# A change to a kernel

A Trainium2 kernel in Tile for eight cores. Each change is traced through the code before it is run; then its result is given, and at the end why.

## The inputs

From the reference program:

~~~python
D_MODEL = 1024
BATCH = 1
SEQ = 128
DEPTH = 1
DEC_BATCH = 1
DEC_SEQ = 512
PAST_LEN = 128
GRID_W = 64
HEAD_DIM = 64
ATTN_DIM = D_MODEL // 2
N_HEADS = ATTN_DIM // HEAD_DIM
N_KV = 2
KV_GROUP = N_HEADS // N_KV
KV_DIM = N_KV * HEAD_DIM
CONV_DIM = D_MODEL - ATTN_DIM
CONV_WIDTH = 3
D_FF = -(-(8 * D_MODEL) // (3 * 256)) * 256
IN_DIM = ATTN_DIM + 2 * KV_DIM + 3 * CONV_DIM
ROT_PAIRS = HEAD_DIM // 4
ROPE_THETA = 10000.0
Q_BLOCK = 128
RMS_EPS = 1e-6
kernel_name = "hymba_diffusion_prefix_step"
_drawn_inputs = setup_float32
def setup_float32(seed: int = 0) -> dict:
    key = jax.random.key(0)
    ks = jax.random.split(key, 20)
    f = jnp.float32
    nrm = lambda k, shape, s: jax.random.normal(k, shape, f) * s
    return {
        "x_prompt": nrm(ks[0], (BATCH, SEQ, D_MODEL), 1.0),
        "x_sample": nrm(ks[1], (DEC_BATCH, DEC_SEQ, D_MODEL), 1.0),
        "c": nrm(ks[2], (DEC_BATCH, D_MODEL), 1.0),
        "cache_k": nrm(ks[3], (DEC_BATCH, DEPTH, PAST_LEN, N_KV, HEAD_DIM), 1.0),
        "cache_v": nrm(ks[4], (DEC_BATCH, DEPTH, PAST_LEN, N_KV, HEAD_DIM), 1.0),
        "c_ctx": nrm(ks[5], (D_MODEL,), 1.0),
        "norm_mix": 1.0 + nrm(ks[6], (DEPTH, D_MODEL), 0.02),
        "norm_ffn": 1.0 + nrm(ks[7], (DEPTH, D_MODEL), 0.02),
        "w_ada": nrm(ks[8], (DEPTH, D_MODEL, 6 * D_MODEL), 0.5 * D_MODEL ** -0.5),
        "b_ada": nrm(ks[9], (DEPTH, 6 * D_MODEL), 0.02),
        "w_in": nrm(ks[10], (DEPTH, D_MODEL, IN_DIM), D_MODEL ** -0.5),
        "q_norm": 1.0 + nrm(ks[11], (DEPTH, HEAD_DIM), 0.02),
        "k_norm": 1.0 + nrm(ks[12], (DEPTH, HEAD_DIM), 0.02),
        "conv_w": nrm(ks[13], (DEPTH, CONV_WIDTH, CONV_DIM), CONV_WIDTH ** -0.5),
        "attn_out_norm": 1.0 + nrm(ks[14], (DEPTH, ATTN_DIM), 0.02),
        "conv_out_norm": 1.0 + nrm(ks[15], (DEPTH, CONV_DIM), 0.02),
        "w_out": nrm(ks[16], (DEPTH, D_MODEL, D_MODEL), D_MODEL ** -0.5),
        "w_gate_up": nrm(ks[17], (DEPTH, D_MODEL, 2 * D_FF), D_MODEL ** -0.5),
        "w_down": nrm(ks[18], (DEPTH, D_FF, D_MODEL), D_FF ** -0.5),
    }
def setup_float32(seed=0):
    import zlib
    import numpy as np
    out = dict(_drawn_inputs(seed))
    spreads = {}
    factors = {'norm_mix': 2.856,
     'norm_ffn': 8.0,
     'q_norm': 8.0,
     'k_norm': 3.159,
     'attn_out_norm': 8.0,
     'conv_out_norm': 8.0}
    for name, (base, spread) in spreads.items():
        noise = np.random.default_rng([zlib.crc32(name.encode()), seed]).standard_normal(out[name].shape)
        drawn = base * np.exp(spread * noise) if base else spread * noise
        out[name] = __import__('jax').numpy.asarray(drawn.astype(out[name].dtype))
    for name, factor in factors.items():
        out[name] = (out[name] * factor).astype(out[name].dtype)
    return out
def setup_inputs():
    return {k: jnp.asarray(v).astype(jnp.bfloat16) for k, v in setup_float32(0).items()}
~~~

## The kernel

This version passes the check below. Parts that the changes do not touch are left out, as marked.

~~~python
import numpy as np
import ml_dtypes
import concourse.bass as bass
from concourse import mybir
BF = mybir.dt.bfloat16
F32 = mybir.dt.float32
AF = mybir.ActivationFunctionType
OP = mybir.AluOpType
AX = mybir.AxisListType
EPS = 1e-6
R8 = ("core_a", "core_b", "hbm")
def input_shard_spec():
    return {
        "c": (None, R8),
        "c_ctx": (R8,),
        "w_ada": (None, R8, None),
        "w_down": (None, R8, None),
        "conv_w": (None, None, R8),
        "cache_k": (None, None, None, "core_a", None),
        "cache_v": (None, None, None, "core_a", None),
    }
def _rope():
# ... lines 23 to 28 left out
    C = np.stack([c, c], axis=2).reshape(4, 128, 64).transpose(1, 0, 2)
    S = np.stack([-s, s], axis=2).reshape(4, 128, 64).transpose(1, 0, 2)
    return np.ascontiguousarray(np.stack([C, S], axis=1)).reshape(128, 512).astype(np.float32)
ID, BD, ON, SEL = 0, 128, 256, 384
NCONST = SEL + 64
# ... lines 34 to 43 left out
FT = [(0, 128), (128, 128), (256, 96)]
GRP = [(0, 0, 16), (1, 16, 32), (1, 48, 32)]
def kernel(tc, ins, outs):
    nc = tc.nc
    V, A, P, T, SY = nc.vector, nc.scalar, nc.gpsimd, nc.tensor, nc.sync
    d_const = nc.inline_tensor(_consts(), name="cst")
    d_rope = nc.inline_tensor(_rope(), name="ropet")
    with tc.sbuf_pool(name="sb", bufs=1) as sb, tc.psum_pool(name="ps", bufs=1) as pp:
        def t_(shape, name, dt=BF, tag=None):
            return sb.tile(shape, dt, name=name, tag=tag or name)
        def ps(shape, bank, dt=F32):
            return pp.tile(shape, dt, name=f"ps{bank}", tag=f"b{bank}")
        m1a = t_([128, 8, 32], "m1a", F32)
        m2a = t_([128, 8, 64], "m2a", F32)
        mg = [t_([128, 8, w], f"mg{i}") for i, (_, _, w) in enumerate(GRP)]
        h2r = [t_([128, 8, 8, w], f"h2r{i}") for i, (_, _, w) in enumerate(GRP)]
        rv = [t_([128, w // 16, 1024], f"rv{i}") for i, (_, _, w) in enumerate(GRP)]
        gall = t_([96, 8, 1024], "gall")
        shared = [m1a, m2a, *mg, *h2r, *rv, gall]
        with tc.collective(replica_groups=[list(range(8))], shared_outs=[s[:] for s in shared],
                           sems=16) as cc, tc.manual_schedule():
            sems = list(cc.sems)
            def send(dst, src, **kw):
                s = sems.pop(0)
                n = cc.remote_dma_broadcast_einops(dst, src, remote_sem=s, **kw)
                return lambda: cc.wait_inc(s, n, acquire=[dst])
            ct = t_([128, 2], "ct")
            cst = t_([128, NCONST], "cstt")
            vec = t_([56, 128], "vec")
            vec2 = t_([19, 128], "vec2")
            with nc.allow_non_contiguous_dma(reason="tiny column loads"):
                A.dma_start(out=ct[:, 0:1], in_=ins["c_ctx"][:].unsqueeze(1))
                A.dma_start(out=ct[:, 1:2], in_=ins["c"][0, :].unsqueeze(1))
            wa = t_([128, 2048], "wa", tag="sh1")
            x = t_([128, 5, 1024], "x")
            SY.dma_start(out=wa[:], in_=ins["w_ada"][0, :, 0:2048])
            A.dma_start(out=cst[:], in_=d_const[:])
            SY.dma_start(out=vec[0:48, :], in_=ins["b_ada"][0].rearrange("(a b) -> a b", b=128))
            SY.dma_start(out=vec[48:56, :], in_=ins["norm_mix"][0].rearrange("(a b) -> a b", b=128))
            A.preload_act_table_set("natural_log_exp_and_others")
            SY.dma_start(out=x[:, 0, :], in_=ins["x_prompt"][0])
            SY.dma_start(out=x[:, 1:3, :], in_=ins["x_sample"][0, 0:256].rearrange("(j p) n -> p j n", p=128))
            pid = SY.partition_id()
            grp = pid // 4
            win = ins["w_in"][0].rearrange("(k p) n -> p k n", p=128)
            wqkv = t_([128, 8, 3, 64], "wqkv")
            wkvo = t_([128, 8, 2, 64], "wkvo")
            wc = t_([128, 8, 3, 64], "wc")
            rtab = t_([128, 2, 4, 64], "rtab", F32)
            gk = t_([128, 2, 64], "gk")
            ck = t_([128, 64], "ck")
            vaug = t_([128, 6, 128], "vaug")
            xo = t_([80, 1024], "xo")
            wa2 = t_([128, 4096], "wa2")
            wo = t_([128, 8, 1024], "wo")
            wgu = t_([128, 8, 2, 352], "wgu")
            wg_d = ins["w_gate_up"][0].rearrange("(k p) n -> p k n", p=128)
            wd = t_([128, 3, 1024], "wd")
            kTa = t_([64, 6, 128], "kTa")
            qTa = t_([64, 5, 128], "qTa")
            def loads_0():
                SY.dma_start(out=x[:, 3:5, :], in_=ins["x_sample"][0, 256:512].rearrange("(j p) n -> p j n", p=128))
                SY.dma_start(out=wqkv[:, :, 0, :], in_=win[:, :, bass.ds(pid * 64, 64)])
                SY.dma_start(out=wqkv[:, :, 1, :], in_=win[:, :, bass.ds(grp * 64 + 512, 64)])
                SY.dma_start(out=wqkv[:, :, 2, :], in_=win[:, :, bass.ds(grp * 64 + 640, 64)])
            def loads_1():
                for t in range(3):
                    SY.dma_start(out=wc[:, :, t, :], in_=win[:, :, bass.ds(pid * 64 + (768 + 512 * t), 64)])
                SY.dma_start(out=rtab[:], in_=d_rope[:].rearrange("a (b c d) -> a b c d", b=2, c=4))
                SY.dma_start(out=gk[:, 0, :], in_=ins["q_norm"][0].partition_broadcast(128))
                SY.dma_start(out=gk[:, 1, :], in_=ins["k_norm"][0].partition_broadcast(128))
                SY.dma_start(out=vec2[0:8, :], in_=ins["norm_ffn"][0].rearrange("(a b) -> a b", b=128))
                SY.dma_start(out=vec2[8:16, 0:64], in_=ins["attn_out_norm"][0].rearrange("(a b) -> a b", b=64))
                SY.dma_start(out=vec2[8:16, 64:128], in_=ins["conv_out_norm"][0].rearrange("(a b) -> a b", b=64))
                SY.dma_start(out=vec2[16:19, 0:64], in_=ins["conv_w"][0])
                SY.dma_start(out=vec2[16:19, 64:128], in_=ins["conv_w"][0])
                SY.dma_start(out=ck[:], in_=ins["cache_k"][0, 0, :, 0, :])
                SY.dma_start(out=vaug[:, 4, 0:64], in_=ins["cache_v"][0, 0, :, 0, :])
                for q in range(2):
                    SY.dma_start(out=wa2[:, q * 2048:2048 + q * 2048], in_=ins["w_ada"][0, :, 2048 + q * 2048:4096 + q * 2048])
                SY.dma_start(out=wkvo[:, :, 0, :], in_=win[:, :, bass.ds(grp * -64 + 576, 64)])
                SY.dma_start(out=wkvo[:, :, 1, :], in_=win[:, :, bass.ds(grp * -64 + 704, 64)])
                SY.dma_start(out=xo[0:16, :], in_=ins["x_prompt"][0, bass.ds(pid * 16, 16), :])
                for h in range(2):
                    SY.dma_start(out=xo[16 + 32 * h:48 + 32 * h, :], in_=ins["x_sample"][0, bass.ds(pid * 32 + 256 * h, 32), :])
                SY.dma_start(out=wo[0:64], in_=ins["w_out"][0, 0:512, :].rearrange("(r p) n -> p r n", p=64))
                SY.dma_start(out=wo[64:128], in_=ins["w_out"][0, 512:1024, :].rearrange("(r p) n -> p r n", p=64))
            def loads_2():
                for t in range(2):
                    SY.dma_start(out=wgu[:, :, t, :], in_=wg_d[:, :, bass.ds(pid * 352 + 2816 * t, 352)])
            def loads_3():
                for f, (o, n) in enumerate(FT):
                    SY.dma_start(out=wd[0:n, f, :], in_=ins["w_down"][0, o:o + n, :])
# ... lines 137 to 141 left out
            ident = cst[:, ID:ID + 128]
            def keep_warm(n, bank):
                pt = ps([128, 512], bank)
                for _ in range(n):
                    T.matmul(pt[:], warm[:, 0:128], warm[:], start=True, stop=True)
            def rsqrt(out, src, tmp, scale=1.0):
                A.activation(tmp, src, AF.Ln, scale=scale, bias=eps[0:src.shape[0], :])
                A.activation(out, tmp, AF.Exp, scale=-0.5)
# ... lines 150 to 162 left out
            def ada_bias():
# ... lines 164 to 167 left out
                for o in (8, 32):
                    V.tensor_scalar(b8[:, o:o + 8], b8[:, o:o + 8], 0.125, None, OP.add)
            def ada_send(c0, n, recv, name, w, bank, gate=None):
                pt = ps([128, n, 4], bank)
                for j in range(n):
                    T.matmul(pt[:, j, :], w[:, j * 128:(j + 1) * 128], cs[:].rearrange("p a b -> p (a b)"), start=True, stop=True)
                if c0 == 0:
                    ada_bias()
                part = t_([128, n, 2], name + "p", F32)
                V.tensor_tensor(part[:], pt[:, :, 0:2], b8[:, c0:c0 + n].unsqueeze(2).to_broadcast([128, n, 2]), OP.add)
                V.tensor_tensor(part[:], pt[:, :, 2:4], part[:], OP.add)
                if gate is not None:
                    V.tensor_copy(gate, part[0:1, 0, 0:1])
                return send(recv[:], part[:].rearrange("p a b -> p (a b)"), repeat="R p c -> S p R c")
            def ada_recv(wait, n, recv, name):
                wait()
                m = t_([128, n, 2], name, F32)
                V.tensor_reduce(m[:].rearrange("p a b -> p (a b)"), recv[:].rearrange("p r c -> p c r"), AX.X, OP.add)
                return m
            w1 = ada_send(0, 16, m1a, "m1", wa, 6, gate=wc[0:1, 0, 0, 0:1])
            loads_0()
            loads_1()
            ssx = t_([128, 5], "ssx", F32)
            rx = t_([128, 2, 5], "rx", F32)
            dg = t_([128, 5, 128], "dg")
            jk = [t_([128, 1024], f"jk{i}", tag=("tcs", "tss")[i]) for i in range(2)]
            def xnorm(js):
                for j in js:
                    if j in (0, 1, 3):
                        A.activation(jk[0][:], x[:, j, :], AF.Square, accum_out=ssx[:, j:j + 1])
                    else:
                        V.scalar_tensor_tensor(jk[1][:], x[:, j, :], 1.0, x[:, j, :], OP.mult, OP.mult, accum_out=ssx[:, j:j + 1])
                s = slice(js[0], js[-1] + 1)
                rsqrt(rx[:, 0, s], ssx[:, s], rx[:, 1, s], scale=1.0 / 1024)
                for j in js:
                    V.tensor_scalar(dg[:, j, :], ident, rx[:, 0, j:j + 1], None, OP.mult)
            keep_warm(4, 0)
            xnorm([0])
            xnorm([1, 2])
            xnorm([3, 4])
            keep_warm(5, 0)
            m1 = ada_recv(w1, 16, m1a, "m1")
            sh1 = m1[:, 0:8, :]
            a1 = t_([128, 8, 2], "a1", F32)
            V.tensor_tensor(a1[:], m1[:, 8:16, :], nm.unsqueeze(2).to_broadcast([128, 8, 2]), OP.mult)
            def modulate(i, out, src, k, c):
                if i % 2:
                    A.activation(out, src, AF.Identity, bias=sh1[:, k, c:c + 1], scale=a1[:, k, c:c + 1])
                else:
                    V.tensor_scalar(out, src, a1[:, k, c:c + 1], sh1[:, k, c:c + 1], OP.mult, OP.add)
            hP = t_([128, 8, 128], "hP")
            hS = t_([128, 8, 512], "hS")
            for q in range(2):
                pt = ps([128, 4, 128], 6 + q)
                for k in range(4):
                    kk = q * 4 + k
                    T.matmul(pt[:, k, :], x[:, 0, kk * 128:(kk + 1) * 128], dg[:, 0, :], start=True, stop=True)
                for k in range(4):
                    modulate(k, hP[:, q * 4 + k, :], pt[:, k, :], q * 4 + k, 0)
            pP = ps([128, 448], 0)
            pcA = ps([128, 512], 3)
            pU = ps([128, 320], 4)
# ... lines 230 to 232 left out
            gks = t_([128, 2, 64], "gks", F32)
            def half(ap, h):
                r = ap.rearrange("p t (a h i) -> p t a h i", a=2, h=2)
                return r[:, :, :, h, :]
            for h in range(2):
                P.tensor_copy(half(gks[:], h), half(gkf[:], 1 - h))
            CT = t_([128, 4, 2, 64], "CT", F32)
            ST = t_([128, 4, 2, 64], "ST", F32)
            for t in range(2):
                P.tensor_tensor(CT[:, :, t, :], rtab[:, 0], gkf[:, t, :].unsqueeze(1).to_broadcast([128, 4, 64]), OP.mult)
                P.tensor_tensor(ST[:, :, t, :], rtab[:, 1], gks[:, t, :].unsqueeze(1).to_broadcast([128, 4, 64]), OP.mult)
            pq = pp.tile([128, 4, 256], F32, name="pq", tag="b12")
            catT = [t_([128, 8, w], f"catT{i}") for i, (_, _, w) in enumerate(GRP)]
            def conv_z(n, gc, u, name):
                gcs = t_([128, n], name + "g", F32)
                A.copy(gcs[64:128, :], gc)
                z = t_([128, n + 2], name + "z", F32)
                V.memset(z[64:128, 0:1], 0.0)
                V.memset(z[64:128, n + 1:n + 2], 0.0)
                q = n // 2
                for h in range(2):
                    V.tensor_tensor(z[64:128, 1 + q * h:1 + q * h + q], gcs[64:128, q * h:q * h + q], u[64 * h:64 * h + 64, :], OP.mult)
                y = t_([128, n], name + "y", F32)
                A.activation(y[64:128, :], z[64:128, 1:n + 1], AF.Copy, scale=vT2[64:128, 17:18])
                return z, y
            def conv_y(z, y, o, n, gb, dst):
                ys = y[64:128, o:o + n]
                V.scalar_tensor_tensor(ys, z[64:128, o:o + n], vT2[64:128, 16:17], ys, OP.mult, OP.add)
                V.scalar_tensor_tensor(ys, z[64:128, o + 2:o + n + 2], vT2[64:128, 18:19], ys, OP.mult, OP.add)
                V.tensor_tensor(dst[64:128], ys.rearrange("p (s u) -> p s u", s=8), gb.rearrange("p (s u) -> p s u", s=8), OP.mult)
            hts = []
            def trans(k):
                pt = ps([128, 512], 6 + k % 2)
                for j in range(4):
                    T.matmul(pt[:, j * 128:(j + 1) * 128], x[:, j + 1, k * 128:(k + 1) * 128], dg[:, j + 1, :], start=True, stop=True)
                modulate(k, hS[:, k, :], pt[:], k, 1)
            trans(0)
            for k in range(8):
                if k < 7:
                    trans(k + 1)
                if k == 6:
                    w2 = ada_send(16, 32, m2a, "m2", wa2, 5)
                w3 = wqkv[:, k].rearrange("p a b -> p (a b)")
# ... lines 276 to 304 left out
            pkt = ps([64, 6, 128], 6, BF)
            pqt = ps([64, 5, 128], 7, BF)
            T.transpose(pkt[:, 4, :], ck[:], ident)
            A.activation(sqs[:, :, 1, :], pqv[:, :, 1, :], AF.Square)
            V.tensor_reduce(ss[:, 1, :], sqs[:, :, 1, :], AX.X, OP.add)
            A.activation(sqs[:, :, 0, :], pqv[:, :, 0, :], AF.Square)
            rsqrt(rr[:, 0, 1], ss[:, 1], rr[:, 1, 1], scale=1.0 / 64)
            sqp = t_([128, 3, 64], "sqp", F32)
            ssp = t_([128, 3], "ssp", F32)
            rrp = t_([128, 2, 3], "rrp", F32)
            A.activation(sqp[:, 0:2, :].rearrange("p a b -> p (a b)"), pP[:, 0:128], AF.Square)
            def rope(a, sl):
                n = sl.stop - sl.start
                V.tensor_tensor(tcs[:, a, sl], pqv[:, sl, a, :], CT[:, sl, a, :], OP.mult)
                for h in range(2):
                    V.tensor_tensor(half(tss[:, a, sl], h), half(pqv[:, sl, a, :], 1 - h), half(ST[:, sl, a, :], h), OP.mult)
                V.tensor_tensor(tcs[:, a, sl], tcs[:, a, sl], tss[:, a, sl], OP.add)
                V.tensor_tensor(qkr[:, a, sl], tcs[:, a, sl], rr[:, 0, a, sl].unsqueeze(2).to_broadcast([128, n, 64]), OP.mult)
            rope(1, slice(0, 4))
            V.tensor_reduce(ss[:, 0, :], sqs[:, :, 0, :], AX.X, OP.add)
            rsqrt(rr[:, 0, 0], ss[:, 0], rr[:, 1, 0], scale=1.0 / 64)
            V.tensor_reduce(ssp[:, 0:2], sqp[:, 0:2], AX.X, OP.add)
            rsqrt(rrp[:, 0, 0:2], ssp[:, 0:2], rrp[:, 1, 0:2], scale=1.0 / 64)
            qkp = t_([128, 2, 64], "qkp")
            kvo = t_([128, 2, 2, 64], "kvo")
            A.copy(vT2[:], pvt[:])
            V.scalar_tensor_tensor(qkp[:, 1, :], pP[:, 64:128], rrp[:, 0, 1:2], gkf[:, 1, :], OP.mult, OP.mult)
            for j in range(4):
                T.transpose(pkt[:, j, :], qkr[:, 1, j, :], ident)
            T.transpose(pkt[:, 5, :], qkp[:, 1, :], ident)
            A.copy(kTa[:], pkt[:])
            rope(0, slice(0, 2))
            V.scalar_tensor_tensor(qkp[:, 0, :], pP[:, 0:64], rrp[:, 0, 0:1], gkf[:, 0, :], OP.mult, OP.mult)
            for j in range(2):
                T.transpose(pqt[:, j, :], qkr[:, 0, j, :], ident)
            T.transpose(pqt[:, 4, :], qkp[:, 0, :], ident)
            A.copy(qTa[:, 0:2, :], pqt[:, 0:2, :])
            A.copy(qTa[:, 4, :], pqt[:, 4, :])
            rope(0, slice(2, 4))
            for j in range(2, 4):
                T.transpose(pqt[:, j, :], qkr[:, 0, j, :], ident)
            A.copy(qTa[:, 2:4, :], pqt[:, 2:4, :])
            A.copy(vaug[:, 0:4, 0:64], pqv[:, :, 2, :])
            A.copy(vaug[:, 5, 0:64], pP[:, 128:192])
            sc = ps([128, 4, 128], 5)
            s01 = pp.tile([128, 2, 512], F32, name="s01", tag="b12")
            nmj = t_([128, 4, 2], "nmj", F32)
# ... lines 352 to 356 left out
            sj = [s01[:, 0, :], s01[:, 1, :], s2[:], s3[:]]
            def scores(j):
                T.matmul(sj[j], qTa[:, j, :], kTa[:, 0:4, :].rearrange("p a b -> p (a b)"), start=True, stop=True)
                T.matmul(sc[:, j, :], qTa[:, j, :], kTa[:, 4, :], start=True, stop=True, skip_group_check=True)
            def maxes(j):
                V.tensor_reduce(nmj[:, j, 0:1], sj[j], AX.X, OP.max, negate=True)
                V.tensor_reduce(nmj[:, j, 1:2], sc[:, j, :], AX.X, OP.max, negate=True)
                V.tensor_tensor(nmx[:, j:j + 1], nmj[:, j, 0:1], nmj[:, j, 1:2], OP.min)
            def pass2(h, s4, sl):
                q2 = qTa[:, 2 * h:2 * h + 2, :].rearrange("p a b -> p (a b)")
                for i in range(5):
                    T.matmul(s4[i], kTa[:, i, :], q2, start=(i % 2 == 0), stop=False, skip_group_check=True)
                for i in range(5):
                    for j in range(2):
                        jj = 2 * h + j
                        T.matmul(s4[i][:, j * 128:(j + 1) * 128], nmx[:, jj:jj + 1].to_broadcast([128, 128]), ident,
                                 start=False, stop=True, skip_group_check=True)
                for ap, i0, n in sl:
                    A.activation(pTj[:, h, i0:i0 + n, :], ap, AF.Exp)
            def values(h, po):
                for i in range(5):
                    T.matmul(po, vaug[:, i, :], pTj[:, h, i, :], start=(i == 0), stop=(i == 4), skip_group_check=True)
                A.activation(rec[:, h, 0, :], po[64:128], AF.Ln)
                A.activation(rec[:, h, 1, :], rec[:, h, 0, :], AF.Exp, scale=-1.0)
                V.tensor_tensor(catT[1 + h][0:64], po[0:64].rearrange("p (s u) -> p s u", s=8),
                                rec[:, h, 1, :].rearrange("p (s u) -> p s u", s=8), OP.mult)
            kvs = t_([128, 2, 64], "kvs", F32)
            zc, yc = conv_z(512, pcA[64:128, :], pU[:, 0:256], "cs")
            scores(0)
            scores(1)
            A.copy(kvs[:].rearrange("p a b -> p (a b)"), pP[:, 320:448])
            gpb = t_([64, 128], "gpb", F32)
            A.copy(gpb[:], pP[0:64, 192:320])
            zp, yp = conv_z(128, pP[64:128, 192:320], pU[:, 256:320], "cp")
            maxes(0)
            pa = ps([128, 4, 128], 0)
            T.matmul(pa[:, 0, :], qTa[:, 4, :], kTa[:, 5, :], start=True, stop=True)
            scores(2)
            scores(3)
            V.tensor_reduce(nmx[:, 4:5], pa[:, 0, :], AX.X, OP.max, negate=True)
            maxes(1)
            T.matmul(pa[:, 1, :], kTa[:, 5, :], qTa[:, 4, :], start=True, stop=False, skip_group_check=True)
            T.matmul(pa[:, 1, :], nmx[:, 4:5].to_broadcast([128, 128]), ident, start=False, stop=True, skip_group_check=True)
            pTp = t_([128, 128], "pTp")
            A.activation(pTp[:], pa[:, 1, :], AF.Exp)
            st0 = pp.tile([128, 2, 512], F32, name="st0", tag="b12")
            st0b = ps([128, 2, 256], 3)
            hv = st0[:].rearrange("p a (b c) -> p (a b) c", b=2)
            conv_y(zp, yp, 0, 128, gpb[:], catT[0])
            conv_y(zc, yc, 0, 256, pcA[0:64, 0:256], catT[1])
            conv_y(zc, yc, 256, 256, pcA[0:64, 256:512], catT[2])
            T.matmul(pa[:, 2, :], vaug[:, 5, :], pTp[:], start=True, stop=True, skip_group_check=True)
            recp = t_([64, 2, 128], "recp", F32)
            A.activation(recp[:, 0, :], pa[64:128, 2, :], AF.Ln)
            A.activation(recp[:, 1, :], recp[:, 0, :], AF.Exp, scale=-1.0)
            pass2(0, [hv[:, i, :] for i in range(4)] + [st0b[:, 0, :]],
                  [(hv[:, 0:2, :], 0, 2), (hv[:, 2:4, :], 2, 2), (st0b[:, 0, :].unsqueeze(1), 4, 1)])
            V.tensor_tensor(catT[0][0:64], pa[0:64, 2, :].rearrange("p (s u) -> p s u", s=8),
                            recp[:, 1, :].rearrange("p (s u) -> p s u", s=8), OP.mult)
            m2 = ada_recv(w2, 32, m2a, "m2")
            wmg = [None] * 3
            wmg[0] = send(mg[0][:], catT[0][:], rearrange="R p S c -> S p R c")
            maxes(2)
            maxes(3)
            values(0, st0b[:, 1, :])
            wmg[0]()
            wmg[1] = send(mg[1][:], catT[1][:], rearrange="R p S c -> S p R c")
            st1 = [ps([128, 2, 256], b) for b in (6, 7, 4)]
            pass2(1, [st1[i // 2][:, i % 2, :] for i in range(5)],
                  [(st1[0][:], 0, 2), (st1[1][:], 2, 2), (st1[2][:, 0:1, :], 4, 1)])
            P.tensor_copy(wgu[0:1, 0, 0, 0:1], mg[0][0:1, 0, 0:1])
            loads_2()
            A.activation(sqp[:, 2, :], kvs[:, 0, :], AF.Square)
            V.tensor_reduce(ssp[:, 2:3], sqp[:, 2, :], AX.X, OP.add)
            rsqrt(rrp[:, 0, 2:3], ssp[:, 2:3], rrp[:, 1, 2:3], scale=1.0 / 64)
# ... lines 432 to 434 left out
            V.tensor_copy(kvo[:, 1, 0, :], vaug[:, 5, 0:64])
            for t in range(2):
                SY.dma_start(out=outs[2 + t][0, 0], in_=kvo[:, t])
            a2 = t_([128, 8, 2], "a2", F32)
            V.tensor_tensor(a2[:], m2[:, 16:24, :], nf.unsqueeze(2).to_broadcast([128, 8, 2]), OP.mult)
            g2b = t_([128, 8, 2], "g2b")
            V.tensor_copy(g2b[:], m2[:, 24:32, :])
            xT = t_([128, 8, 80], "xT")
            pt = ps([128, 8, 80], 5, BF)
            for k in range(8):
                T.transpose(pt[:, k, :], xo[:, k * 128:(k + 1) * 128], cst[0:80, ID:ID + 80])
            V.tensor_copy(xT[:], pt[:])
            values(1, st1[2][:, 1, :])
            wmg[1]()
            wmg[2] = send(mg[2][:], catT[2][:], rearrange="R p S c -> S p R c")
            wmg[2]()
            P.tensor_copy(wd[0:1, 0, 0:1], mg[1][0:1, 0, 0:1])
            loads_3()
            G2 = t_([128, 2, 1024], "G2", F32)
            xmb = t_([128, 8, 80], "xmb")
            dbank = [0, 3, 4]
            def dense(i, out):
                c, o, w = GRP[i]
                m = mg[i]
                pd = ps([128, 10, w], dbank[i])
                msq = t_([128, 8, w], f"msq{i}")
                A.activation(msq[:], m[:], AF.Square)
                mgg = t_([128, 8, w], f"mgg{i}")
                V.tensor_tensor(mgg[:], m[:], vT2[:, 8:16].unsqueeze(2).to_broadcast([128, 8, w]), OP.mult)
                for r in range(8):
                    T.matmul(pd[:, 8, :], cst[:, BD:BD + 128], msq[:, r, :], start=(r == 0), stop=(r == 7), skip_group_check=True)
                rr = t_([128, 4, w], f"rrd{i}", F32)
                rsqrt(rr[:, 0, :], pd[:, 8, :], rr[:, 1, :])
                mgs = t_([128, 8, w], f"mgs{i}")
                V.tensor_tensor(mgs[:], mgg[:], rr[:, 0, :].unsqueeze(1).to_broadcast([128, 8, w]), OP.mult)
                yield
                xm = t_([128, 8, w], f"xm{i}", F32)
                xsq = t_([128, 8, w], f"xsq{i}")
                xa = t_([128, 8, w], f"xa{i}", F32)
                for n2 in range(2):
                    sl = slice(n2 * 4, n2 * 4 + 4)
                    for n in range(4):
                        nn = n2 * 4 + n
                        for r in range(8):
                            T.matmul(pd[:, nn, :], wo[:, r, nn * 128:(nn + 1) * 128], mgs[:, r, :], start=(r == 0), stop=(r == 7), skip_group_check=True)
                    yield
                for n2 in range(2):
                    sl = slice(n2 * 4, n2 * 4 + 4)
                    V.tensor_tensor(xm[:, sl, :], pd[:, sl, :], m2[:, sl, c:c + 1].to_broadcast([128, 4, w]), OP.mult)
                    V.tensor_tensor(xm[:, sl, :], xm[:, sl, :], xT[:, sl, o:o + w], OP.add)
                    A.activation(xsq[:, sl, :], xm[:, sl, :], AF.Square)
                    V.tensor_tensor(xa[:, sl, :], xm[:, sl, :], a2[:, sl, c:c + 1].to_broadcast([128, 4, w]), OP.mult)
                yield
                for nn in range(8):
                    T.matmul(pd[:, 9, :], cst[:, ON:ON + 128], xsq[:, nn, :], start=(nn == 0), stop=(nn == 7), skip_group_check=True)
                rsqrt(rr[:, 2, :], pd[:, 9, :], rr[:, 3, :])
                V.tensor_tensor(xa[:], xa[:], rr[:, 2, :].unsqueeze(1).to_broadcast([128, 8, w]), OP.mult)
                h2 = t_([128, 8, w], f"h2{i}")
                V.tensor_tensor(h2[:], xa[:], m2[:, 8:16, c:c + 1].to_broadcast([128, 8, w]), OP.add)
                A.copy(xmb[:, :, o:o + w], xm[:])
                out.append(send(h2r[i][:], h2[:], repeat="R p k t -> S p R k t"))
                yield
            act = [t_([128, 3, w // 16, 8, 16], f"act{i}") for i, (_, _, w) in enumerate(GRP)]
            gu = {}
            def gate_up(i, f, pg, pu):
                _, _, w = GRP[i]
                fo, fm = FT[f]
                for (pt, t) in ((pg, 0), (pu, 1)):
                    for k in range(8):
                        T.matmul(pt[0:fm, :], wgu[:, k, t, fo:fo + fm], h2r[i][:, :, k, :], start=(k == 0), stop=(k == 7), skip_group_check=True)
            def glu(i, f, pg, pu):
# ... lines 506 to 508 left out
                sg = sb.tile([128, 8 * w], F32, name="sg", tag=f"sg{i}", bufs=2)
# ... lines 510 to 539 left out
            def store(i, wait):
                wait()
                if i == 0:
                    SY.dma_start(out=outs[0][0].rearrange("(r u) n -> u r n", u=16), in_=gall[0:16])
                else:
                    SY.dma_start(out=outs[1][0].rearrange("(h r v) n -> h v r n", h=2, r=8)[i - 1], in_=gall[32 * i:32 * i + 32])
            def g2rows(ci):
                pt = pp.tile([128, 2, 512], F32, name="pg2", tag="b12")
                for n in range(2):
                    for j in range(4):
                        T.matmul(pt[:, n, j * 128:(j + 1) * 128], g2b[:, n * 4 + j, ci:ci + 1].to_broadcast([128, 128]), ident, start=True, stop=True)
                A.copy(G2[:, ci, :], pt[:].rearrange("p a b -> p (a b)"))
            wh = []
            dP, d0, d1 = dense(0, wh), dense(1, wh), dense(2, wh)
            def step(d, n=1):
                for _ in range(n):
                    next(d)
# ... lines 557 to 561 left out
            step(d1, 1)
            step(d0, 1)
            step(d1, 2)
            step(d0, 1)
            step(d1, 1)
            wh[0]()
            gpp = pp.tile([128, 2, 512], F32, name="gpp", tag="b12")
            gate_up(0, 0, gpp[:, 0, 0:128], gpp[:, 1, 0:128])
            step(d1, 1)
# ... lines 571 to 595 left out
            pf = pp.tile([128, 2, 512], F32, name="pf", tag="b12")
# ... lines 597 to 620 left out
~~~

## The check

Each version is built for the chip and then run in the instruction-level simulator with its race detector on. The run must end, and the outputs must be finite and agree with the reference within bounds. A version can fail by a data race, a semaphore race, a deadlock, NaN or inf, wrong values, a read of memory that it has not written, or a refusal by the build. The simulator fills memory that was never written with NaN and refuses most reads of bytes that still belong to an earlier tile. Tile gives a tile its slot at its first write; tiles of one tag take their slots in the order in which the code first writes them, while other ready work may be reordered; a deadlock over slots is found when the kernel is built. The race detector takes semaphore waits and drains, with what follows from them, as order. Queue order serves between TensorE's matmuls and transposes, except in the row-tile case below; on another engine it does not order a compute instruction's write after an earlier compute instruction's read, whatever the distance. It also counts as data races, when nothing orders them, two engines on one PSUM bank and 32-partition quadrant, reads included; two matmuls from different row tiles of one tiling mode into one bank and quadrant; and two Pool instructions in which different Q7 cores both read or both write the same 16 partitions, the cores being counted from each operand's start partition. A wait on an engine's compute instruction covers its earlier compute instructions. Most reads of SBUF or PSUM bytes last written under another tensor's name are refused, padding included.

## Change 1, to the kernel above

~~~diff
--- before.py
+++ after.py
@@ -11,6 +11,7 @@
 R8 = ("core_a", "core_b", "hbm")
 def input_shard_spec():
     return {
+        "x_prompt": (None, R8, None),
         "c": (None, R8),
         "c_ctx": (R8,),
         "w_ada": (None, R8, None),
@@ -59,9 +60,10 @@
         h2r = [t_([128, 8, 8, w], f"h2r{i}") for i, (_, _, w) in enumerate(GRP)]
         rv = [t_([128, w // 16, 1024], f"rv{i}") for i, (_, _, w) in enumerate(GRP)]
         gall = t_([96, 8, 1024], "gall")
-        shared = [m1a, m2a, *mg, *h2r, *rv, gall]
+        hX = [t_([128, 8, 4, 80], f"hX{i}") for i in range(2)]
+        shared = [m1a, m2a, *hX, *mg, *h2r, *rv, gall]
         with tc.collective(replica_groups=[list(range(8))], shared_outs=[s[:] for s in shared],
-                           sems=16) as cc, tc.manual_schedule():
+                           sems=18) as cc, tc.manual_schedule():
             sems = list(cc.sems)
             def send(dst, src, **kw):
                 s = sems.pop(0)
@@ -75,16 +77,17 @@
                 A.dma_start(out=ct[:, 0:1], in_=ins["c_ctx"][:].unsqueeze(1))
                 A.dma_start(out=ct[:, 1:2], in_=ins["c"][0, :].unsqueeze(1))
             wa = t_([128, 2048], "wa", tag="sh1")
-            x = t_([128, 5, 1024], "x")
+            xo = t_([80, 1024], "xo")
             SY.dma_start(out=wa[:], in_=ins["w_ada"][0, :, 0:2048])
             A.dma_start(out=cst[:], in_=d_const[:])
             SY.dma_start(out=vec[0:48, :], in_=ins["b_ada"][0].rearrange("(a b) -> a b", b=128))
             SY.dma_start(out=vec[48:56, :], in_=ins["norm_mix"][0].rearrange("(a b) -> a b", b=128))
             A.preload_act_table_set("natural_log_exp_and_others")
-            SY.dma_start(out=x[:, 0, :], in_=ins["x_prompt"][0])
-            SY.dma_start(out=x[:, 1:3, :], in_=ins["x_sample"][0, 0:256].rearrange("(j p) n -> p j n", p=128))
+            SY.dma_start(out=xo[0:16, :], in_=ins["x_prompt"][0])
             pid = SY.partition_id()
             grp = pid // 4
+            for h in range(2):
+                SY.dma_start(out=xo[16 + 32 * h:48 + 32 * h, :], in_=ins["x_sample"][0, bass.ds(pid * 32 + 256 * h, 32), :])
             win = ins["w_in"][0].rearrange("(k p) n -> p k n", p=128)
             wqkv = t_([128, 8, 3, 64], "wqkv")
             wkvo = t_([128, 8, 2, 64], "wkvo")
@@ -93,7 +96,6 @@
             gk = t_([128, 2, 64], "gk")
             ck = t_([128, 64], "ck")
             vaug = t_([128, 6, 128], "vaug")
-            xo = t_([80, 1024], "xo")
             wa2 = t_([128, 4096], "wa2")
             wo = t_([128, 8, 1024], "wo")
             wgu = t_([128, 8, 2, 352], "wgu")
@@ -102,13 +104,12 @@
             kTa = t_([64, 6, 128], "kTa")
             qTa = t_([64, 5, 128], "qTa")
             def loads_0():
-                SY.dma_start(out=x[:, 3:5, :], in_=ins["x_sample"][0, 256:512].rearrange("(j p) n -> p j n", p=128))
                 SY.dma_start(out=wqkv[:, :, 0, :], in_=win[:, :, bass.ds(pid * 64, 64)])
                 SY.dma_start(out=wqkv[:, :, 1, :], in_=win[:, :, bass.ds(grp * 64 + 512, 64)])
                 SY.dma_start(out=wqkv[:, :, 2, :], in_=win[:, :, bass.ds(grp * 64 + 640, 64)])
-            def loads_1():
                 for t in range(3):
                     SY.dma_start(out=wc[:, :, t, :], in_=win[:, :, bass.ds(pid * 64 + (768 + 512 * t), 64)])
+            def loads_1():
                 SY.dma_start(out=rtab[:], in_=d_rope[:].rearrange("a (b c d) -> a b c d", b=2, c=4))
                 SY.dma_start(out=gk[:, 0, :], in_=ins["q_norm"][0].partition_broadcast(128))
                 SY.dma_start(out=gk[:, 1, :], in_=ins["k_norm"][0].partition_broadcast(128))
@@ -123,9 +124,6 @@
                     SY.dma_start(out=wa2[:, q * 2048:2048 + q * 2048], in_=ins["w_ada"][0, :, 2048 + q * 2048:4096 + q * 2048])
                 SY.dma_start(out=wkvo[:, :, 0, :], in_=win[:, :, bass.ds(grp * -64 + 576, 64)])
                 SY.dma_start(out=wkvo[:, :, 1, :], in_=win[:, :, bass.ds(grp * -64 + 704, 64)])
-                SY.dma_start(out=xo[0:16, :], in_=ins["x_prompt"][0, bass.ds(pid * 16, 16), :])
-                for h in range(2):
-                    SY.dma_start(out=xo[16 + 32 * h:48 + 32 * h, :], in_=ins["x_sample"][0, bass.ds(pid * 32 + 256 * h, 32), :])
                 SY.dma_start(out=wo[0:64], in_=ins["w_out"][0, 0:512, :].rearrange("(r p) n -> p r n", p=64))
                 SY.dma_start(out=wo[64:128], in_=ins["w_out"][0, 512:1024, :].rearrange("(r p) n -> p r n", p=64))
             def loads_2():
@@ -184,46 +182,59 @@
                 m = t_([128, n, 2], name, F32)
                 V.tensor_reduce(m[:].rearrange("p a b -> p (a b)"), recv[:].rearrange("p r c -> p c r"), AX.X, OP.add)
                 return m
-            w1 = ada_send(0, 16, m1a, "m1", wa, 6, gate=wc[0:1, 0, 0, 0:1])
             loads_0()
-            loads_1()
-            ssx = t_([128, 5], "ssx", F32)
-            rx = t_([128, 2, 5], "rx", F32)
-            dg = t_([128, 5, 128], "dg")
-            jk = [t_([128, 1024], f"jk{i}", tag=("tcs", "tss")[i]) for i in range(2)]
-            def xnorm(js):
-                for j in js:
-                    if j in (0, 1, 3):
-                        A.activation(jk[0][:], x[:, j, :], AF.Square, accum_out=ssx[:, j:j + 1])
-                    else:
-                        V.scalar_tensor_tensor(jk[1][:], x[:, j, :], 1.0, x[:, j, :], OP.mult, OP.mult, accum_out=ssx[:, j:j + 1])
-                s = slice(js[0], js[-1] + 1)
-                rsqrt(rx[:, 0, s], ssx[:, s], rx[:, 1, s], scale=1.0 / 1024)
-                for j in js:
-                    V.tensor_scalar(dg[:, j, :], ident, rx[:, 0, j:j + 1], None, OP.mult)
-            keep_warm(4, 0)
-            xnorm([0])
-            xnorm([1, 2])
-            xnorm([3, 4])
-            keep_warm(5, 0)
+            w1 = ada_send(0, 16, m1a, "m1", wa, 6)
+            ssx = t_([80, 1], "ssx", F32)
+            rx = t_([80, 2], "rx", F32)
+            dgf = t_([80, 80], "dgf", F32)
+            dg = t_([80, 2, 80], "dg")
+            jk = t_([80, 1024], "jk", tag="tcs")
+            A.activation(jk[:], xo[:], AF.Square, accum_out=ssx[:])
+            rsqrt(rx[:, 0:1], ssx[:], rx[:, 1:2], scale=1.0 / 1024)
+            V.tensor_scalar(dgf[:], cst[0:80, ID:ID + 80], rx[:, 0:1], None, OP.mult)
+            V.tensor_copy(dg[:, 0, :], dgf[:])
+            V.tensor_tensor(dg[:, 1, :], dgf[:], dg[:, 0, :], OP.subtract)
+            xtp = [ps([128, 4, 80], 6 + q) for q in range(2)]
+            for k in range(8):
+                for t in range(2):
+                    T.matmul(xtp[k // 4][:, k % 4, :], xo[:, k * 128:(k + 1) * 128], dg[:, t, :], start=(t == 0), stop=(t == 1))
+            xT = t_([128, 8, 80], "xT")
+            pt = ps([128, 8, 80], 5, BF)
+            for k in range(8):
+                T.transpose(pt[:, k, :], xo[:, k * 128:(k + 1) * 128], cst[0:80, ID:ID + 80])
+            keep_warm(12, 0)
             m1 = ada_recv(w1, 16, m1a, "m1")
             sh1 = m1[:, 0:8, :]
             a1 = t_([128, 8, 2], "a1", F32)
             V.tensor_tensor(a1[:], m1[:, 8:16, :], nm.unsqueeze(2).to_broadcast([128, 8, 2]), OP.mult)
-            def modulate(i, out, src, k, c):
-                if i % 2:
-                    A.activation(out, src, AF.Identity, bias=sh1[:, k, c:c + 1], scale=a1[:, k, c:c + 1])
-                else:
-                    V.tensor_scalar(out, src, a1[:, k, c:c + 1], sh1[:, k, c:c + 1], OP.mult, OP.add)
+            hown = t_([128, 8, 80], "hown")
+            wx = []
+            for q in range(2):
+                for kk in range(4):
+                    k = 4 * q + kk
+                    for c, sl in ((1, slice(16, 80)), (0, slice(0, 16))):
+                        if (k + c) % 2:
+                            A.activation(hown[:, k, sl], xtp[q][:, kk, sl], AF.Identity, bias=sh1[:, k, c:c + 1], scale=a1[:, k, c:c + 1])
+                        else:
+                            V.tensor_scalar(hown[:, k, sl], xtp[q][:, kk, sl], a1[:, k, c:c + 1], sh1[:, k, c:c + 1], OP.mult, OP.add)
+                wx.append(send(hX[q][:], hown[:, 4 * q:4 * q + 4, :], repeat="R p k t -> S p R k t"))
+            V.tensor_copy(rtab[0:1, 0, 0, 0:1], hown[0:1, 7, 0:1])
+            loads_1()
+            loads_2()
+            loads_3()
+            V.tensor_copy(xT[:], pt[:])
             hP = t_([128, 8, 128], "hP")
             hS = t_([128, 8, 512], "hS")
+            keep_warm(8, 0)
+            def relayout(k):
+                q, kk = k // 4, k % 4
+                A.copy(hP[:, k, :].rearrange("p (r u) -> p r u", r=8), hX[q][:, :, kk, 0:16])
+                V.tensor_copy(hS[:, k, :].rearrange("p (g r u) -> p r g u", g=2, r=8),
+                              hX[q][:, :, kk, 16:80].rearrange("p r (g u) -> p r g u", g=2))
             for q in range(2):
-                pt = ps([128, 4, 128], 6 + q)
-                for k in range(4):
-                    kk = q * 4 + k
-                    T.matmul(pt[:, k, :], x[:, 0, kk * 128:(kk + 1) * 128], dg[:, 0, :], start=True, stop=True)
-                for k in range(4):
-                    modulate(k, hP[:, q * 4 + k, :], pt[:, k, :], q * 4 + k, 0)
+                wx[q]()
+                for kk in range(4):
+                    relayout(4 * q + kk)
             pP = ps([128, 448], 0)
             pcA = ps([128, 512], 3)
             pU = ps([128, 320], 4)
@@ -243,9 +254,7 @@
                 P.tensor_tensor(ST[:, :, t, :], rtab[:, 1], gks[:, t, :].unsqueeze(1).to_broadcast([128, 4, 64]), OP.mult)
             pq = pp.tile([128, 4, 256], F32, name="pq", tag="b12")
             catT = [t_([128, 8, w], f"catT{i}") for i, (_, _, w) in enumerate(GRP)]
-            def conv_z(n, gc, u, name):
-                gcs = t_([128, n], name + "g", F32)
-                A.copy(gcs[64:128, :], gc)
+            def conv_z(n, gcs, u, name):
                 z = t_([128, n + 2], name + "z", F32)
                 V.memset(z[64:128, 0:1], 0.0)
                 V.memset(z[64:128, n + 1:n + 2], 0.0)
@@ -260,16 +269,7 @@
                 V.scalar_tensor_tensor(ys, z[64:128, o:o + n], vT2[64:128, 16:17], ys, OP.mult, OP.add)
                 V.scalar_tensor_tensor(ys, z[64:128, o + 2:o + n + 2], vT2[64:128, 18:19], ys, OP.mult, OP.add)
                 V.tensor_tensor(dst[64:128], ys.rearrange("p (s u) -> p s u", s=8), gb.rearrange("p (s u) -> p s u", s=8), OP.mult)
-            hts = []
-            def trans(k):
-                pt = ps([128, 512], 6 + k % 2)
-                for j in range(4):
-                    T.matmul(pt[:, j * 128:(j + 1) * 128], x[:, j + 1, k * 128:(k + 1) * 128], dg[:, j + 1, :], start=True, stop=True)
-                modulate(k, hS[:, k, :], pt[:], k, 1)
-            trans(0)
             for k in range(8):
-                if k < 7:
-                    trans(k + 1)
                 if k == 6:
                     w2 = ada_send(16, 32, m2a, "m2", wa2, 5)
                 w3 = wqkv[:, k].rearrange("p a b -> p (a b)")
@@ -305,47 +305,47 @@
             pkt = ps([64, 6, 128], 6, BF)
             pqt = ps([64, 5, 128], 7, BF)
             T.transpose(pkt[:, 4, :], ck[:], ident)
-            A.activation(sqs[:, :, 1, :], pqv[:, :, 1, :], AF.Square)
-            V.tensor_reduce(ss[:, 1, :], sqs[:, :, 1, :], AX.X, OP.add)
-            A.activation(sqs[:, :, 0, :], pqv[:, :, 0, :], AF.Square)
-            rsqrt(rr[:, 0, 1], ss[:, 1], rr[:, 1, 1], scale=1.0 / 64)
             sqp = t_([128, 3, 64], "sqp", F32)
             ssp = t_([128, 3], "ssp", F32)
             rrp = t_([128, 2, 3], "rrp", F32)
-            A.activation(sqp[:, 0:2, :].rearrange("p a b -> p (a b)"), pP[:, 0:128], AF.Square)
-            def rope(a, sl):
-                n = sl.stop - sl.start
+            qkp = t_([128, 2, 64], "qkp")
+            kvo = t_([128, 2, 2, 64], "kvo")
+            def rope1(a, sl):
                 V.tensor_tensor(tcs[:, a, sl], pqv[:, sl, a, :], CT[:, sl, a, :], OP.mult)
                 for h in range(2):
                     V.tensor_tensor(half(tss[:, a, sl], h), half(pqv[:, sl, a, :], 1 - h), half(ST[:, sl, a, :], h), OP.mult)
                 V.tensor_tensor(tcs[:, a, sl], tcs[:, a, sl], tss[:, a, sl], OP.add)
+            def rope2(a, sl):
+                n = sl.stop - sl.start
                 V.tensor_tensor(qkr[:, a, sl], tcs[:, a, sl], rr[:, 0, a, sl].unsqueeze(2).to_broadcast([128, n, 64]), OP.mult)
-            rope(1, slice(0, 4))
+            lo, hi = slice(0, 2), slice(2, 4)
+            A.copy(vT2[:], pvt[:])
+            A.activation(sqs[:, :, 1, :], pqv[:, :, 1, :], AF.Square)
+            V.tensor_tensor(tcs[:, 1], pqv[:, :, 1, :], CT[:, :, 1, :], OP.mult)
+            V.tensor_reduce(ss[:, 1, :], sqs[:, :, 1, :], AX.X, OP.add)
+            A.activation(sqs[:, :, 0, :], pqv[:, :, 0, :], AF.Square)
+            rsqrt(rr[:, 0, 1], ss[:, 1], rr[:, 1, 1], scale=1.0 / 64)
+            for h in range(2):
+                V.tensor_tensor(half(tss[:, 1], h), half(pqv[:, :, 1, :], 1 - h), half(ST[:, :, 1, :], h), OP.mult)
+            V.tensor_tensor(tcs[:, 1], tcs[:, 1], tss[:, 1], OP.add)
+            rope2(1, slice(0, 4))
+            for j in range(4):
+                T.transpose(pkt[:, j, :], qkr[:, 1, j, :], ident)
             V.tensor_reduce(ss[:, 0, :], sqs[:, :, 0, :], AX.X, OP.add)
             rsqrt(rr[:, 0, 0], ss[:, 0], rr[:, 1, 0], scale=1.0 / 64)
+            rope1(0, lo)
+            rope2(0, lo)
+            for j in range(2):
+                T.transpose(pqt[:, j, :], qkr[:, 0, j, :], ident)
+            A.copy(kTa[:, 0:5, :], pkt[:, 0:5, :])
+            A.copy(qTa[:, 0:2, :], pqt[:, 0:2, :])
+            A.activation(sqp[:, 0:2, :].rearrange("p a b -> p (a b)"), pP[:, 0:128], AF.Square)
+            rope1(0, hi)
+            rope2(0, hi)
             V.tensor_reduce(ssp[:, 0:2], sqp[:, 0:2], AX.X, OP.add)
             rsqrt(rrp[:, 0, 0:2], ssp[:, 0:2], rrp[:, 1, 0:2], scale=1.0 / 64)
-            qkp = t_([128, 2, 64], "qkp")
-            kvo = t_([128, 2, 2, 64], "kvo")
-            A.copy(vT2[:], pvt[:])
-            V.scalar_tensor_tensor(qkp[:, 1, :], pP[:, 64:128], rrp[:, 0, 1:2], gkf[:, 1, :], OP.mult, OP.mult)
-            for j in range(4):
-                T.transpose(pkt[:, j, :], qkr[:, 1, j, :], ident)
-            T.transpose(pkt[:, 5, :], qkp[:, 1, :], ident)
-            A.copy(kTa[:], pkt[:])
-            rope(0, slice(0, 2))
-            V.scalar_tensor_tensor(qkp[:, 0, :], pP[:, 0:64], rrp[:, 0, 0:1], gkf[:, 0, :], OP.mult, OP.mult)
-            for j in range(2):
-                T.transpose(pqt[:, j, :], qkr[:, 0, j, :], ident)
-            T.transpose(pqt[:, 4, :], qkp[:, 0, :], ident)
-            A.copy(qTa[:, 0:2, :], pqt[:, 0:2, :])
-            A.copy(qTa[:, 4, :], pqt[:, 4, :])
-            rope(0, slice(2, 4))
-            for j in range(2, 4):
-                T.transpose(pqt[:, j, :], qkr[:, 0, j, :], ident)
-            A.copy(qTa[:, 2:4, :], pqt[:, 2:4, :])
-            A.copy(vaug[:, 0:4, 0:64], pqv[:, :, 2, :])
-            A.copy(vaug[:, 5, 0:64], pP[:, 128:192])
+            gcs = t_([128, 512], "csg", F32)
+            A.copy(gcs[64:128, :], pcA[64:128, :])
             sc = ps([128, 4, 128], 5)
             s01 = pp.tile([128, 2, 512], F32, name="s01", tag="b12")
             nmj = t_([128, 4, 2], "nmj", F32)
@@ -381,51 +381,69 @@
                 V.tensor_tensor(catT[1 + h][0:64], po[0:64].rearrange("p (s u) -> p s u", s=8),
                                 rec[:, h, 1, :].rearrange("p (s u) -> p s u", s=8), OP.mult)
             kvs = t_([128, 2, 64], "kvs", F32)
-            zc, yc = conv_z(512, pcA[64:128, :], pU[:, 0:256], "cs")
             scores(0)
             scores(1)
+            for j in range(2, 4):
+                T.transpose(pqt[:, j, :], qkr[:, 0, j, :], ident)
+            for t in (1, 0):
+                V.scalar_tensor_tensor(qkp[:, t, :], pP[:, t * 64:t * 64 + 64], rrp[:, 0, t:t + 1], gkf[:, t, :], OP.mult, OP.mult)
+            T.transpose(pkt[:, 5, :], qkp[:, 1, :], ident)
+            T.transpose(pqt[:, 4, :], qkp[:, 0, :], ident)
+            A.copy(qTa[:, 2:5, :], pqt[:, 2:5, :])
+            A.copy(kTa[:, 5, :], pkt[:, 5, :])
+            maxes(0)
+            maxes(1)
+            gps = t_([128, 128], "gps", F32)
+            gpb = t_([64, 128], "gpb", F32)
+            A.copy(vaug[:, 0:4, 0:64], pqv[:, :, 2, :])
+            zc, yc = conv_z(512, gcs, pU[:, 0:256], "cs")
+            A.copy(vaug[:, 5, 0:64], pP[:, 128:192])
             A.copy(kvs[:].rearrange("p a b -> p (a b)"), pP[:, 320:448])
-            gpb = t_([64, 128], "gpb", F32)
             A.copy(gpb[:], pP[0:64, 192:320])
-            zp, yp = conv_z(128, pP[64:128, 192:320], pU[:, 256:320], "cp")
-            maxes(0)
+            A.copy(gps[64:128, :], pP[64:128, 192:320])
+            zp, yp = conv_z(128, gps, pU[:, 256:320], "cp")
+            scores(2)
+            scores(3)
             pa = ps([128, 4, 128], 0)
             T.matmul(pa[:, 0, :], qTa[:, 4, :], kTa[:, 5, :], start=True, stop=True)
-            scores(2)
-            scores(3)
+            st0 = pp.tile([128, 2, 512], F32, name="st0", tag="b12")
+            st0b = ps([128, 2, 256], 4)
+            hv = st0[:].rearrange("p a (b c) -> p (a b) c", b=2)
+            pass2(0, [hv[:, i, :] for i in range(4)] + [st0b[:, 0, :]],
+                  [(hv[:, 0:2, :], 0, 2), (hv[:, 2:4, :], 2, 2), (st0b[:, 0, :].unsqueeze(1), 4, 1)])
             V.tensor_reduce(nmx[:, 4:5], pa[:, 0, :], AX.X, OP.max, negate=True)
-            maxes(1)
             T.matmul(pa[:, 1, :], kTa[:, 5, :], qTa[:, 4, :], start=True, stop=False, skip_group_check=True)
             T.matmul(pa[:, 1, :], nmx[:, 4:5].to_broadcast([128, 128]), ident, start=False, stop=True, skip_group_check=True)
             pTp = t_([128, 128], "pTp")
             A.activation(pTp[:], pa[:, 1, :], AF.Exp)
-            st0 = pp.tile([128, 2, 512], F32, name="st0", tag="b12")
-            st0b = ps([128, 2, 256], 3)
-            hv = st0[:].rearrange("p a (b c) -> p (a b) c", b=2)
             conv_y(zp, yp, 0, 128, gpb[:], catT[0])
-            conv_y(zc, yc, 0, 256, pcA[0:64, 0:256], catT[1])
-            conv_y(zc, yc, 256, 256, pcA[0:64, 256:512], catT[2])
             T.matmul(pa[:, 2, :], vaug[:, 5, :], pTp[:], start=True, stop=True, skip_group_check=True)
             recp = t_([64, 2, 128], "recp", F32)
             A.activation(recp[:, 0, :], pa[64:128, 2, :], AF.Ln)
             A.activation(recp[:, 1, :], recp[:, 0, :], AF.Exp, scale=-1.0)
-            pass2(0, [hv[:, i, :] for i in range(4)] + [st0b[:, 0, :]],
-                  [(hv[:, 0:2, :], 0, 2), (hv[:, 2:4, :], 2, 2), (st0b[:, 0, :].unsqueeze(1), 4, 1)])
+            maxes(2)
             V.tensor_tensor(catT[0][0:64], pa[0:64, 2, :].rearrange("p (s u) -> p s u", s=8),
                             recp[:, 1, :].rearrange("p (s u) -> p s u", s=8), OP.mult)
             m2 = ada_recv(w2, 32, m2a, "m2")
             wmg = [None] * 3
             wmg[0] = send(mg[0][:], catT[0][:], rearrange="R p S c -> S p R c")
-            maxes(2)
             maxes(3)
+            conv_y(zc, yc, 0, 256, pcA[0:64, 0:256], catT[1])
             values(0, st0b[:, 1, :])
             wmg[0]()
             wmg[1] = send(mg[1][:], catT[1][:], rearrange="R p S c -> S p R c")
-            st1 = [ps([128, 2, 256], b) for b in (6, 7, 4)]
+            conv_y(zc, yc, 256, 256, pcA[0:64, 256:512], catT[2])
+            st1 = [ps([128, 2, 256], b) for b in (6, 7, 3)]
             pass2(1, [st1[i // 2][:, i % 2, :] for i in range(5)],
                   [(st1[0][:], 0, 2), (st1[1][:], 2, 2), (st1[2][:, 0:1, :], 4, 1)])
-            P.tensor_copy(wgu[0:1, 0, 0, 0:1], mg[0][0:1, 0, 0:1])
-            loads_2()
+            a2 = t_([128, 8, 2], "a2", F32)
+            V.tensor_tensor(a2[:], m2[:, 16:24, :], nf.unsqueeze(2).to_broadcast([128, 8, 2]), OP.mult)
+            g2b = t_([128, 8, 2], "g2b")
+            V.tensor_copy(g2b[:], m2[:, 24:32, :])
+            values(1, st1[2][:, 1, :])
+            wmg[1]()
+            wmg[2] = send(mg[2][:], catT[2][:], rearrange="R p S c -> S p R c")
+            wmg[2]()
             A.activation(sqp[:, 2, :], kvs[:, 0, :], AF.Square)
             V.tensor_reduce(ssp[:, 2:3], sqp[:, 2, :], AX.X, OP.add)
             rsqrt(rrp[:, 0, 2:3], ssp[:, 2:3], rrp[:, 1, 2:3], scale=1.0 / 64)
@@ -435,24 +453,9 @@
             V.tensor_copy(kvo[:, 1, 0, :], vaug[:, 5, 0:64])
             for t in range(2):
                 SY.dma_start(out=outs[2 + t][0, 0], in_=kvo[:, t])
-            a2 = t_([128, 8, 2], "a2", F32)
-            V.tensor_tensor(a2[:], m2[:, 16:24, :], nf.unsqueeze(2).to_broadcast([128, 8, 2]), OP.mult)
-            g2b = t_([128, 8, 2], "g2b")
-            V.tensor_copy(g2b[:], m2[:, 24:32, :])
-            xT = t_([128, 8, 80], "xT")
-            pt = ps([128, 8, 80], 5, BF)
-            for k in range(8):
-                T.transpose(pt[:, k, :], xo[:, k * 128:(k + 1) * 128], cst[0:80, ID:ID + 80])
-            V.tensor_copy(xT[:], pt[:])
-            values(1, st1[2][:, 1, :])
-            wmg[1]()
-            wmg[2] = send(mg[2][:], catT[2][:], rearrange="R p S c -> S p R c")
-            wmg[2]()
-            P.tensor_copy(wd[0:1, 0, 0:1], mg[1][0:1, 0, 0:1])
-            loads_3()
             G2 = t_([128, 2, 1024], "G2", F32)
             xmb = t_([128, 8, 80], "xmb")
-            dbank = [0, 3, 4]
+            dbank = [0, 4, 3]
             def dense(i, out):
                 c, o, w = GRP[i]
                 m = mg[i]
@@ -562,9 +565,9 @@
             step(d1, 1)
             step(d0, 1)
             step(d1, 2)
+            wh[0]()
             step(d0, 1)
             step(d1, 1)
-            wh[0]()
             gpp = pp.tile([128, 2, 512], F32, name="gpp", tag="b12")
             gate_up(0, 0, gpp[:, 0, 0:128], gpp[:, 1, 0:128])
             step(d1, 1)
~~~

### Trace

1. The diff, hunk by hunk.
   - `input_shard_spec`: `x_prompt` becomes sharded by rows.
   - Shared buffers: `hX[0..1]`, [128,8,4,80] bf16, are added; `sems` goes from 16 to 18.
   - `x` is removed. `xo` moves up and is loaded before `loads_0`.
   - Loads: the `wc` loads go into `loads_0`; the `x` load and the late `xo` loads go.
   - Front: `xnorm` on 80 rows, `xtp` in banks 6 and 7, `pt` in bank 5, `hown`, two sends, `loads_1` to `loads_3` early, `relayout` into `hP` and `hS`.
   - `conv_z` takes an SBUF `gcs`; `trans` is removed.
   - Middle: `rope` is split into `rope1` and `rope2`, and the reads of `pP` and `pqv` move.
   - Attention: `scores`, `maxes`, `pass2` and `conv_y` are reordered; `st0b` goes from bank 3 to 4 and the third `st1` from bank 4 to 3.
   - Tail: `xT` moves out, the `wgu` and `wd` gates go, `dbank` becomes [0,4,3], and `wh[0]()` comes earlier.

2. Shard and row order. 128 rows over eight cores give 16, the shape of `xo[0:16, :]`. Does the order under `R8` agree with `pid`? `w_down` is sharded by `R8` while `wgu` is taken at `pid * 352`, and the two must meet on the same D_FF slice, so the orders agree. `xo` is fully written: rows 0:16, 16:48 and 48:80.

3. Norm and transpose. `jk` is [80,1024] bf16, 2048 bytes, under tag "tcs", written before the `tcs` of `rope1`. `ssx` is [80,1], and `rsqrt` slices `eps[0:80]`. `dg[:,0]` is the rounded diagonal and `dg[:,1]` the rest. The matmul has K=80, M=128, N=80. For k=0, t=0 starts `xtp[0][:,0,:]` and t=1 adds; for k=1 the start clears the bank's bits, but the group of k=0 is already finished. The Trainium skill's PSUM page says that a start clears bits and not data, so sequential groups stay whole. k=7 ends in `xtp[1][:,3,:]`. Each tile takes 4*80*4 = 1280 bytes, inside a bank.

4. Banks at the front. Bank 6 is first the 16-column tile of `ada_send`, then `xtp[0]`, later `pkt`; code order is first-write order. Bank 5 is `pt` (8*80*2 = 1280 bytes), read by `V.tensor_copy(xT[:], pt[:])` before `ada_send(16, ...)` in bank 5 at k == 6. No printed assignment changes the outer `pt` in between: those in `keep_warm` and `ada_send` are local. In the printed lines bank 0 has two `keep_warm` tiles and then `pP`. These are in order.

5. The exchange. `hown[:, 4q:4q+4, :]` is [128,4,80], and `repeat="R p k t -> S p R k t"` gives `hX[q]` as [128,8,4,80], the form that the `h2r` send uses. Columns 16:80 and 0:16 are both written for each k. The count of sends grows by two, as `sems` does. Every send comes before its own wait, `wx[q]()`, and `hX` is not used before.
   `relayout`: for r=0 columns 0:16 go to prompt tokens 0..15, for r=7 to 112..127. For samples, (g,r,u) goes to token 256g+32r+u; g=1, r=7, u=31 gives 511. This matches the `xo` loads.

6. Loads moved early. `V.tensor_copy(rtab[0:1, 0, 0, 0:1], hown[0:1, 7, 0:1])` writes one element, which the DMA then overwrites; the dependency on `hown` comes before all of `loads_1`. `wgu` and `wd` have tags of their own in the printed lines, so dropping the two gates takes away only a delay. `x` of 10240 bytes leaves and two `hX` of 5120 each enter; with the smaller pieces the growth is small.

7. Middle part, tag "b12". `pq` is [128,4,256] F32, 4096 bytes, so two banks. Banks 0, 3, 4, 5, 6, 7 take six more, eight in all, and the pool has `bufs=1`; a second "b12" slot cannot exist. `s01` has tag "b12" too and is first written by `scores(0)`: `T.matmul(sj[j], qTa[:, j, :], ...)` with `sj[0] = s01[:, 0, :]`.
   Which reads of `pq` come after that point? `pqv` is defined in a left-out line. Its indices [128, 4, 3, 64] fit the first 192 of the 256 columns of `pq`, and no other printed name reads `pq`. Taken as a view of `pq`, it is read by `sqs`, `rope1(1)` (inlined), `rope1(0, lo)` and `rope1(0, hi)`, all before `scores(0)`. One read is not:
   `A.copy(vaug[:, 0:4, 0:64], pqv[:, :, 2, :])` now stands after `scores(0)`, `scores(1)`, `maxes(0)`, `maxes(1)`. Before the change it stood ahead of `s01`.

8. Can the slot be freed in time? `s01` needs the release of `pq`, which needs that copy. `tc.manual_schedule()` is taken to keep each engine's code order.
   - TensorE: `scores(0)`, `scores(1)`, then `T.transpose(pqt[:, j, :], ...)` for j = 2, 3, then `pkt[:, 5, :]` and `pqt[:, 4, :]`.
   - ScalarE: `A.copy(qTa[:, 2:5, :], pqt[:, 2:5, :])`, `A.copy(kTa[:, 5, :], ...)`, then the `vaug` copy.
   The `qTa` copy needs transposes that stand behind `scores(0)`; the `vaug` copy stands behind the `qTa` copy; `scores(0)` waits for the `vaug` copy. The cycle is closed. Could a scheduler still break it by moving the `vaug` copy forward? Only by reordering what the manual schedule fixes. `maxes(0)` also waits for `scores(0)`, so VectorE gives no way out.

9. Would another reading of `pqv` avoid it? If a left-out line copied `pq` into SBUF, the slot would be free. Against this, the passing code has `V.tensor_tensor` and ScalarE reading `pqv` directly, the idle Pool engine never reads it, and the `vaug` copy stood just before the "b12" reuse. The view is the likelier reading, though not printed.

10. The remaining places. `pP` is last read by `A.copy(gps[64:128, :], ...)` before `pa` in bank 0. `pU` in bank 4 is read by both `conv_z` calls before `st0b`. `pcA` in bank 3 is read by both `conv_y` calls before `st1[2]` in bank 3. `s01` is read by `maxes(0)` and `maxes(1)` before `st0`. The banks of `s2` and `s3` are left out; `scores(2)` comes after the last `pkt` and `pqt` copies. `qTa[:, 4]` and `kTa[:, 5]` are written before `pa`. In `dense`, bank 4 for i=1 follows `values(0)` and bank 3 for i=2 follows `values(1)`. `wh[0]()` one step earlier comes after its send only if enough steps of `dP` ran in left-out lines; it was already waited for two steps later, with only `d0` and `d1` steps between, so the send is there.

11. Weighing. The exchange and the bank swaps hold in the printed lines. The one fault is the read of `pqv` left behind the first write of `s01` in a one-slot tag, with a ScalarE copy in front of it that needs later TensorE work. Resting on `pqv` being a view of `pq`, the forecast is a deadlock over slots, found when the kernel is built, before any simulation.

Verdict before the run: it deadlocks (chance of passing: 14 in 100).

### Result

The version deadlocked.

~~~text
concourse.bass_interp.DeadlockException: Deadlock detected!
Tile s01_546 (needed by I-554, InstMatmult from kernel.py::359) is waiting for a slot of tag 'b12' of pool 'ps' (bufs=1); all of that tag's slots are held by pq_353.
If the tiles on a line above must be live at the same time, raise bufs= for their tag or give some of them another tag.
Core 0, ins I-555, InstMatmult from kernel.py::360 deadlocked waiting for instruction I-554, InstMatmult from kernel.py::359 to start in instruction I-555
Core 0, ins I-556, InstMatmult from kernel.py::359 deadlocked waiting for instruction I-555, InstMatmult from kernel.py::360 to start in instruction I-556
Core 0, ins I-556, InstMatmult from kernel.py::359 deadlocked waiting for instruction I-554, InstMatmult from kernel.py::359 to start in instruction I-556
Core 0, ins I-557, InstMatmult from kernel.py::360 deadlocked waiting for instruction I-556, InstMatmult from kernel.py::359 to start in instruction I-557
Core 0, ins I-557, InstMatmult from kernel.py::360 deadlocked waiting for instruction I-555, InstMatmult from kernel.py::360 to start in instruction I-557
Core 0, ins I-558, InstMatmult from kernel.py::387 deadlocked waiting for instruction I-557, InstMatmult from kernel.py::360 to start in instruction I-558
Core 0, ins I-559, InstMatmult from kernel.py::387 deadlocked waiting for instruction I-558, InstMatmult from kernel.py::387 to start in instruction I-559
Core 0, ins I-562, InstMatmult from kernel.py::390 deadlocked waiting for instruction I-559, InstMatmult from kernel.py::387 to start in instruction I-562
Core 0, ins I-563, InstMatmult from kernel.py::391 deadlocked waiting for instruction I-558, InstMatmult from kernel.py::387 to start in instruction I-563
Core 0, ins I-563, InstMatmult from kernel.py::391 deadlocked waiting for instruction I-562, InstMatmult from kernels/tile_own_9
~~~

## Trying a fix

Steps 7 and 8 found this fault. I-554 is the first matmul of `scores(0)`; its tile `s01_546` waits for tag `b12`, held by `pq_353` at bufs=1. The unreleased read is likely the `vaug[:, 0:4, 0:64]` copy; it must precede `scores(0)`. The message is cut after I-563.

~~~diff
--- before.py
+++ after.py
@@ -347,4 +347,5 @@
             gcs = t_([128, 512], "csg", F32)
             A.copy(gcs[64:128, :], pcA[64:128, :])
+            A.copy(vaug[:, 0:4, 0:64], pqv[:, :, 2, :])
             sc = ps([128, 4, 128], 5)
             s01 = pp.tile([128, 2, 512], F32, name="s01", tag="b12")
@@ -396,5 +397,4 @@
             gps = t_([128, 128], "gps", F32)
             gpb = t_([64, 128], "gpb", F32)
-            A.copy(vaug[:, 0:4, 0:64], pqv[:, :, 2, :])
             zc, yc = conv_z(512, gcs, pU[:, 0:256], "cs")
             A.copy(vaug[:, 5, 0:64], pP[:, 128:192])
~~~

Every printed read of `pqv` now stands before `scores(0)`, and none of them needs a later TensorE instruction, so `pq` can be released for `s01`. The move adds no tile or byte. The later takers of banks 0, 3 and 4 follow the last printed reads of their predecessors. What remains open is a second fault that the deadlock hid, in the new exchange or in the left-out lines that choose banks for `s2`, `s3` and the tail. Chance of passing: 80 in 100.

The patched version passed the check.

The run confirms that the patch cures the fault: the build orders the program and the simulated run passes. That `pqv` is a view of `pq` was a guess at a left-out line, which the result supports. The patch gives up the late place of one ScalarE copy. The patched version was not run on a chip.

## Why change 1 failed

The deciding rule comes from the stated check and from the message: a tag with one slot gives it to the next tile at that tile's first write, and only once the tile before it no longer holds it, here after the last read of `pq`. Before the change the order of the code protected these lines, because the `vaug[:, 0:4, 0:64]` copy stood ahead of `scores(0)` and needed nothing that TensorE had queued behind it.

On a chip. The build stops while the instructions are being ordered, so no program exists and nothing reaches a chip.

The trace in hindsight. Steps 7 and 8 decided it. Both rested on `pqv` being a view of `pq`, whose definition is left out. The message naming `pq_353` as holder, with the patched version moving only that copy and passing, supports the reading of step 9. Step 8's reading of `tc.manual_schedule()` as keeping each engine's order was a guess that fits the reported chain.

Step 10's `wh[0]()` rested on left-out lines; the patched version keeps that placement and passes. Two details are wrong and change nothing. Step 10 says that `wh[0]()` comes one step earlier, but the diff moves it ahead of two calls, `step(d0, 1)` and `step(d1, 1)`, as the end of that sentence implies. Step 4 calls the first tile of bank 6 a 16-column tile, but it is [128, 16, 4], 64 columns.

To carry over. When a change moves a read of a PSUM tile whose tag has one slot, check that the read still precedes, in code order, the first write of that tag's next tile; if not, check whether its engine must first wait for work queued behind that write.
